# A change to a kernel

A Trainium2 kernel in raw Bass. Each change is traced through the code before it is run; then its result is given, and at the end why.

## The inputs

From the reference program:

~~~python
D_MODEL = 1024
BATCH = 1
SEQ = 1024
DEPTH = 1
CHUNK = 64
HG_HEADS = 4
HG_DK = 128
HG_DV = 128
HG_QK_W = HG_HEADS * HG_DK
HG_V_W = HG_HEADS * HG_DV
ATT_HEADS = 8
ATT_KV_HEADS = 2
ATT_GROUP = ATT_HEADS // ATT_KV_HEADS
ATT_DH = 64
ATT_Q_W = ATT_HEADS * ATT_DH
ATT_KV_W = ATT_KV_HEADS * ATT_DH
WINDOW = 128
WINDOW_CHUNKS = WINDOW // CHUNK
MIX_W = HG_V_W + ATT_Q_W
IN_WIDTHS = (HG_QK_W, HG_QK_W, HG_V_W, HG_V_W, ATT_Q_W, ATT_KV_W, ATT_KV_W)
IN_DIM = sum(IN_WIDTHS)
IN_SPLITS = tuple(sum(IN_WIDTHS[:i + 1]) for i in range(len(IN_WIDTHS) - 1))
N_BUCKETS = 32
MAX_DISTANCE = 128
N_GROUPS = 4
EXPERTS_PER_GROUP = 8
N_EXPERTS = N_GROUPS * EXPERTS_PER_GROUP
TOP_K = 2
D_EXPERT = 512
EXPERT_BLOCK = 256
ALPHA = (2.0 * DEPTH) ** 0.25
BETA = (8.0 * DEPTH) ** -0.25
EPS = 1e-5
kernel_name = "hybrid_hgrn2_swa_sink_hmoe_block"
_drawn_inputs = setup_inputs
def setup_inputs(seed: int = 0) -> dict:
    key = jax.random.key(seed)
    ks = jax.random.split(key, 24)
    L, D = DEPTH, D_MODEL
    def nrm(k, shape, scale):
        return jax.random.normal(k, shape, jnp.float32) * scale
    col_scale = jnp.concatenate([
        jnp.ones((2 * HG_QK_W,), jnp.float32), jnp.full((HG_V_W,), BETA, jnp.float32),
        jnp.ones((HG_V_W + ATT_Q_W + ATT_KV_W,), jnp.float32), jnp.full((ATT_KV_W,), BETA, jnp.float32)])
    return {
        "x": nrm(ks[0], (BATCH, SEQ, D), 1.0),
        "c": nrm(ks[1], (BATCH, D), 1.0),
        "w_in": nrm(ks[2], (L, D, IN_DIM), D ** -0.5) * col_scale,
        "b_in": nrm(ks[3], (L, IN_DIM), 0.02),
        "w_out": nrm(ks[4], (L, MIX_W, D), MIX_W ** -0.5) * BETA,
        "hg_lower": nrm(ks[5], (L + 1, HG_QK_W), 1.0),
        "hg_norm": 1.0 + nrm(ks[6], (L, HG_DV), 0.02),
        "attn_sinks": nrm(ks[7], (L, ATT_HEADS), 0.5),
        "rel_bias": nrm(ks[8], (N_BUCKETS, ATT_HEADS), 0.5),
        "ada_w": nrm(ks[9], (L, D, 6 * D), 0.5 * D ** -0.5),
        "ada_b": nrm(ks[10], (L, 6 * D), 0.02),
        "ln1_g": 1.0 + nrm(ks[11], (L, D), 0.02),
        "ln1_b": nrm(ks[12], (L, D), 0.02),
        "ln2_g": 1.0 + nrm(ks[13], (L, D), 0.02),
        "ln2_b": nrm(ks[14], (L, D), 0.02),
        "w_group": nrm(ks[15], (L, D, N_GROUPS), D ** -0.5),
        "b_group": nrm(ks[16], (L, N_GROUPS), 0.01),
        "w_sub": nrm(ks[17], (L, D, N_EXPERTS), D ** -0.5),
        "b_sub": nrm(ks[18], (L, N_EXPERTS), 0.01),
        "w1": nrm(ks[19], (L, N_EXPERTS, D, D_EXPERT), D ** -0.5),
        "w3": nrm(ks[20], (L, N_EXPERTS, D, D_EXPERT), D ** -0.5) * BETA,
        "w2": nrm(ks[21], (L, N_EXPERTS, D_EXPERT, D), D_EXPERT ** -0.5) * BETA,
    }
def setup_inputs(seed=0):
    import zlib
    import numpy as np
    out = dict(_drawn_inputs(seed))
    spreads = {}
    factors = {'b_in': 8.0,
     'hg_lower': 8.0,
     'hg_norm': 38.069,
     'attn_sinks': 64.0,
     'rel_bias': 8.0,
     'ada_b': 7.154,
     'ln1_g': 7.925,
     'ln1_b': 8.016,
     'ln2_g': 7.618,
     'ln2_b': 7.876,
     'b_group': 64.0,
     'b_sub': 64.0,
     'w_group': 5.041,
     'w_sub': 5.306,
     'w1': 4.964,
     'w3': 4.593,
     'w2': 4.613}
    for name, (base, spread) in spreads.items():
        noise = np.random.default_rng([zlib.crc32(name.encode()), seed]).standard_normal(out[name].shape)
        drawn = base * np.exp(spread * noise) if base else spread * noise
        out[name] = __import__('jax').numpy.asarray(drawn.astype(out[name].dtype))
    for name, factor in factors.items():
        out[name] = (out[name] * factor).astype(out[name].dtype)
    return out
~~~

## The kernel

This version passes the check below. Parts that the changes do not touch are left out, as marked.

~~~python
from contextlib import ExitStack
import numpy as np
import concourse.bass as bass
from concourse import mybir
P = 128
D = 1024
T = 1024
KD = D // P
NT = T // P
CHUNK = 64
HEADS = 4
HALF = 512
UNITS = HEADS * 2
LEVELS = [32, 16, 8, 4, 2, 1]
AH = 8
KVH = 2
GRP = 4
DH = 64
BAND = 192
DIFFS = 320
NG = 4
EPG = 8
DE = 512
BLK = 64
NE = 32
MAX_BLOCKS = 2 * T // BLK + NE
MAX_EXPERT = T // BLK
ALPHA = 2.0 ** 0.25
EPS = 1e-5
NEG = -1.0e30
SLOT = 4096
OUTS = [((1, 1024, 1024), "float32")]
def block_kernel(nc, x, c, w_in, b_in_row, b_in_cols, w_out, hg_lower_cols, hg_norm, attn_sinks, rel_bias,
# ... lines 34 to 36 left out
    ALU, ACT, AX = mybir.AluOpType, mybir.ActivationFunctionType, mybir.AxisListType
    ctx = ExitStack()
    with ctx:
        def sb(name, shape, dt=f32):
            return ctx.enter_context(nc.sbuf_tensor(name, shape, dt))
        def sem(name):
            return ctx.enter_context(nc.semaphore(name))
# ... lines 44 to 46 left out
        cf = sb("cf", [P, 2 * P + MAX_BLOCKS + MAX_EXPERT + NT])
# ... lines 48 to 55 left out
        def slot(s):
            return ring[:, s * SLOT:(s + 1) * SLOT]
# ... lines 58 to 65 left out
        def part(n):
            cut[0] += n
            assert cut[0] <= 17792, cut[0]
            return area[:, cut[0] - n:cut[0]]
# ... lines 70 to 105 left out
        before = part(9 * NE).rearrange("p (t e) -> p t e", t=9)
# ... lines 107 to 120 left out
        def bit(*shape):
            n = int(np.prod(shape))
            at[0] += n
            assert at[0] <= 1024
            v = small[:, at[0] - n:at[0]]
            if len(shape) == 2:
                v = v.rearrange("p (a b) -> p a b", a=shape[0])
            return v
        stats = bit(2, 12)
        mv = bit(2, 2)
        rstd = bit(2, 1)
        lowc = bit(2, HEADS)
        lowd = bit(HEADS)
        lb, oml = bit(HEADS), bit(HEADS)
        bcols = bit(22)
        nbcols = bit(22)
        norm, eps = bit(1), bit(1)
        rel_src = bit(AH)
# ... lines 139 to 165 left out
        ps = ctx.enter_context(nc.psum_tensor("ps", [P, 8 * 512], f32))
        def bank(b, n=1):
            return ps[:, b * 512:(b + n) * 512]
        diffs_d = nc.dram_tensor("diffs_d", [P, AH, DIFFS], f32).ap()
        gates_d = nc.dram_tensor("gates_d", [2, D], f32).ap()
        n2_d = nc.dram_tensor("n2_d", [T, D], f32).ap()
        y_d = nc.dram_tensor("y_d", [2 * T + BLK, D], f32).ap()
        piece_in = [sem(f"piece_in{s}") for s in range(5)]
        consts_in, cols_in, rows_in, x_in = sem("consts_in"), sem("cols_in"), sem("rows_in"), [sem(f"x_in{t}") for t in range(NT)]
        set_up, filled = sem("set_up"), sem("filled")
        cond_in, cond_e, cond_ready = sem("cond_in"), sem("cond_e"), sem("cond_ready")
        xn_ready, xt_done, xt_evac = sem("xn_ready"), sem("xt_done"), sem("xt_evac")
        ada_summed, mod_done, mod_taken, mod_read, row_out = sem("ada_summed"), sem("mod_done"), sem("mod_taken"), sem("mod_read"), sem("row_out")
        lowexp = sem("lowexp")
        rel_rows, trep_done, trep_read, diffs_out, bias_in, bias_ready = (
            sem("rel_rows"), sem("trep_done"), sem("trep_read"), sem("diffs_out"), sem("bias_in"), sem("bias_ready"))
        v_done, v_evac = sem("v_done"), sem("v_evac")
        z_done, z_act, z_dve, z_sig, q_dec = (sem(n) for n in ("z_done", "z_act", "z_dve", "z_sig", "q_dec"))
        var_ready, rstd_ready, rms_ready = sem("var_ready"), sem("rstd_ready"), sem("rms_ready")
        o_scaled = sem("o_scaled")
        h_ready, xv_evac = sem("h_ready"), sem("xv_evac")
        row_ready, sa_clear = sem("row_ready"), sem("sa_clear")
        s_done, s_shift, p_exp, p_ready, pt_done, pt_evac, o_done, o_evac, sa_read = (sem(n) for n in (
            "s_done", "s_shift", "p_exp", "p_ready", "pt_done", "pt_evac", "o_done", "o_evac", "sa_read"))
        f_ready, lf_ready, scanned, e_in, e_out, x_ready, gram_done, gram_read = (sem(n) for n in (
            "f_ready", "lf_ready", "scanned", "e_in", "e_out", "x_ready", "gram_done", "gram_read"))
        dec_out, kd_in, kd_out, kd_ready, kdt_done, kdt_evac, u_done, st_ready, ho_done, sq_ready, ms_done, head_out = (
            sem(n) for n in ("dec_out", "kd_in", "kd_out", "kd_ready", "kdt_done", "kdt_evac", "u_done", "st_ready",
                             "ho_done", "sq_ready", "ms_done", "head_out"))
        mix_done, mix_read, xr_in, r_in, n2_ready, n2_out, t2_done, t2_evac, rt_done, rt_read = (
            sem("mix_done"), sem("mix_read"), [sem("xr_in0"), sem("xr_in1")], sem("r_in"), sem("n2_ready"),
            [sem("n2_out0"), sem("n2_out1")], sem("t2_done"), sem("t2_evac"), sem("rt_done"), sem("rt_read"))
        rexp_in, rexp_out, onehots, ranked, slots_ready, table_done, table_ready, plan_ready, rows_ready = (sem(n) for n in (
            "rexp_in", "rexp_out", "onehots", "ranked", "slots_ready", "table_done", "table_ready", "plan_ready", "rows_ready"))
        w1_in, w3_in, w2_in = ([sem(f"{n}_in{b}") for b in range(2)] for n in ("w1", "w3", "w2"))
        pick_ready = sem("pick_ready")
        xg_in, xg_t, xT_evac = sem("xg_in"), sem("xg_t"), sem("xT_evac")
        gu_done = [sem("gu_done0"), sem("gu_done1")]
        hid_ready, ht_evac = [sem("hid_ready0"), sem("hid_ready1")], [sem("ht_evac0"), sem("ht_evac1")]
        silu_out, ht_done, y_done, y_scaled, y_out = (sem(n) for n in ("silu_out", "ht_done", "y_done", "y_scaled", "y_out"))
        blocks_out, ys_in = sem("blocks_out"), [sem(f"ys_in{t}") for t in range(NT)]
        fin_rows, x2_scaled = sem("fin_rows"), sem("x2_scaled")
        nmr_ready, applied, gained, fin_ready, fin_out = (sem(n) for n in ("nmr_ready", "applied", "gained", "fin_ready", "fin_out"))
        v_chain, a_chain, p_chain = sem("v_chain"), sem("a_chain"), sem("p_chain")
        held = {0: ["ada0", "kv", "wo0"], 1: ["ada1", "aq", "hq"], 2: ["ada2", "hi", "hg"],
                3: ["ada3", "ada4", "ada6", "ada8", "ada10", "hf", "wo1"], 4: ["ada5", "ada7", "ada9", "ada11"]}
        place = {n: (s, i + 1) for s, names in held.items() for i, n in enumerate(names)}
        W_COL = {"hq": 0, "hf": 512, "hi": 1024, "hg": 1536, "aq": 2048, "kv": 2560}
        Z0 = 10
        Z_ALL = Z0 + 3 * UNITS
        W1, W3, W2 = (1, 3), (2, 4), (0, 5)
        def arrived(eng, name):
            s, n = place[name]
            eng.wait_ge(piece_in[s], 16 * n)
        def view(name, n=512):
            return slot(place[name][0])[:, 0:KD * n].rearrange("p (k f) -> p k f", k=KD)
        def halves(buf, w):
            v = buf.rearrange("p (n two w) -> p n two w", two=2, w=w)
            return v[:, :, 0, :], v[:, :, 1, :]
        w_in_v = w_in[0].rearrange("(p k) n -> p k n", p=P)
        ada_v = ada_w[0].rearrange("(p k) n -> p k n", p=P)
        block = ctx.enter_context(nc.Block())
        @block.sync
        def _(sp):
            def load(name, src, dst):
                s, n = place[name]
                sp.dma_start(dst, src).then_inc(piece_in[s], 16)
            def load_ada(n):
                load(f"ada{n}", ada_v[:, :, n * 512:(n + 1) * 512], view(f"ada{n}"))
            def load_z(name, n=512):
                load(name, w_in_v[:, :, W_COL[name]:W_COL[name] + n], view(name, n))
            for n in range(4):
                for t in (2 * n, 2 * n + 1):
                    sp.dma_start(xin[t], x[0, t * P:(t + 1) * P, :]).then_inc(x_in[t], 16)
                load_ada(n)
            sp.wait_ge(ada_summed, 1)
            load_z("kv", 256)
            sp.wait_ge(ada_summed, 2)
            load_z("aq")
            sp.wait_ge(ada_summed, 3)
            load_z("hi")
            sp.wait_ge(ada_summed, 4)
            load_ada(4)
            sp.wait_ge(xn_ready, NT)
            load_ada(5)
            for n in range(6, 12):
                sp.wait_ge(ada_summed, n - 1)
                load_ada(n)
            sp.wait_ge(z_done, Z0)
            load_z("hq")
            sp.wait_ge(ada_summed, 11)
            load_z("hf")
            sp.wait_ge(v_done, NT)
            load_z("hg")
            load("wo0", w_out[0, 0:512, :].rearrange("(m p) n -> p m n", p=P), slot(0).rearrange("p (m n) -> p m n", m=4))
            sp.wait_ge(z_done, Z_ALL - 2)
            wo1 = slot(3).rearrange("p (m n) -> p m n", m=4)
            for g in range(KVH):
                rows = w_out[0, 512 + g * 256:768 + g * 256, :].rearrange("(j p) n -> p j n", p=DH)
                sp.dma_start(wo1[g * DH:(g + 1) * DH, :, :], rows).then_inc(piece_in[3], 16)
            def load_gate_up(b, e):
                sp.dma_start(slot(W1[b]), w1[0][e].rearrange("o (p k) f -> (o p) (k f)", p=P)).then_inc(w1_in[b], 16)
                sp.dma_start(slot(W3[b]), w3[0][e].rearrange("o (p k) f -> (o p) (k f)", p=P)).then_inc(w3_in[b], 16)
            def load_down(b, e):
                sp.dma_start(slot(W2[b]).rearrange("p (k f) -> p k f", k=4),
                             w2[0][e].rearrange("o (k p) f -> (o p) k f", p=P)).then_inc(w2_in[b], 16)
            sp.wait_ge(z_done, Z_ALL)
            load_gate_up(0, slice(0, 1))
            sp.wait_ge(mix_done, NT)
            load_down(0, slice(0, 1))
            load_gate_up(1, slice(1, 2))
            load_down(1, slice(1, 2))
            sp.wait_ge(plan_ready, 1)
            with sp.Fori(1, NE // 2) as i:
                for b in range(2):
                    e = i * 2 + b
                    last = sp.value_load(bendi[0:1, bass.ds(e - 2, 1)], min_val=1, max_val=MAX_BLOCKS)
                    sp.wait_ge(gu_done[1], last)
                    load_gate_up(b, bass.ds(e, 1))
                    sp.wait_ge(y_done, last)
                    load_down(b, bass.ds(e, 1))
        @block.gpsimd
        def _(pool):
            nc.gpsimd.memset(ones[:], 1.0).then_inc(set_up, 1)
            nc.gpsimd.memset(keep[:], 1.0).then_inc(filled, 1)
            nc.gpsimd.memset(slot_tok[:, MAX_BLOCKS:], 0).then_inc(set_up, 1)
            nc.gpsimd.memset(eps, EPS)
            nc.gpsimd.memset(mean[:], 1.0 / P).then_inc(set_up, 1)
            pool.wait_ge(filled, 1)
            nc.gpsimd.memset(keep[:].rearrange("p (c s) -> p c s", s=CHUNK)[:, :, 0:1], 0.0).then_inc(set_up, 1)
            pool.wait_ge(set_up, 4)
            pool.wait_ge(trep_read, AH)
            pool.dma_start(diffs_d, trep).then_inc(diffs_out, 16)
            pool.wait_ge(diffs_out, 16)
            skewed = bass.AP(tensor=diffs_d.tensor, offset=P - 1, ap=[[AH * DIFFS - 1, P], [DIFFS, AH], [1, BAND]])
            pool.dma_start(bias, skewed).then_inc(bias_in, 16)
# ... lines 302 to 306 left out
            def gather():
                nc.gpsimd.indirect_dma_start(
                    out=xg[0:BLK, :], out_offset=None, in_=n2_d,
                    in_offset=bass.IndirectOffsetOnAxis(ap=pick[0:BLK, 0:1], axis=0)).then_inc(xg_in, 16)
# ... lines 311 to 318 left out
            with pool.Fori(0, total) as j:
                pool.wait_ge(xg_t, j + 1)
                nc.gpsimd.tensor_copy(pick[0:BLK], slot_tok[0:BLK, bass.ds(j + 1, 1)]).then_inc(pick_ready, 1)
                pool.wait_ge(pick_ready, picks)
                pool.reg_add(picks, picks, 1)
                gather()
            pool.wait_ge(blocks_out, 1)
            for t in range(NT):
                for ch, buf in enumerate((ya, yb)):
                    nc.gpsimd.indirect_dma_start(
                        out=buf[t], out_offset=None, in_=y_d,
                        in_offset=bass.IndirectOffsetOnAxis(ap=yrowi[:, ch, t:t + 1], axis=0)).then_inc(ys_in[t], 16)
            for t in range(NT):
                pool.wait_ge(gained, t + 1)
                nc.gpsimd.tensor_tensor(ya[t], ya[t], b2, ALU.add).then_inc(fin_ready, 1)
        @block.scalar
        def _(act):
            n_link = [0]
            def link(ins):
                n_link[0] += 1
                ins.then_inc(a_chain, 1)
                act.wait_ge(a_chain, n_link[0])
            n_norm = [0]
            def root(s):
                n_norm[0] += 1
                act.wait_ge(var_ready, n_norm[0])
                link(nc.scalar.activation(rstd[:, s, :], mv[:, s, 1:2], ACT.Ln, bias=eps))
                nc.scalar.activation(rstd[:, s, :], rstd[:, s, :], ACT.Exp, scale=-0.5).then_inc(rstd_ready, 1)
            def evac_x(t):
                act.wait_ge(xt_done, t + 1)
                nc.scalar.activation(hT[:, 0:4, t * P:(t + 1) * P],
                                     bank(4 + 2 * (t % 2)).rearrange("p (k t) -> p k t", k=4), ACT.Copy).then_inc(xt_evac, 1)
            def sigmoid(z, col, dst, sem_out):
                act.wait_ge(z_done, z + 1)
                nc.scalar.activation(dst, bank(z % 2), ACT.Exp, bias=nbcols[:, col:col + 1], scale=-1.0).then_inc(z_act, 1)
                act.wait_ge(z_act, z + 1)
                link(nc.scalar.activation(dst, dst, ACT.Ln, bias=ones[:, 0:1]))
                nc.scalar.activation(dst, dst, ACT.Exp, scale=-1.0).then_inc(sem_out, 1)
            nc.scalar.preload_act_table_set("natural_log_exp_and_others")
            act.dma_start(cond[:], c.rearrange("o (p k) -> (o p) k", p=P)).then_inc(cond_in, 16)
            act.dma_start(cf[:], c_f32).then_inc(consts_in, 16)
            act.dma_start(wide_masks, c_masks).then_inc(consts_in, 16)
            act.dma_start(onehot[0:32, :], c_onehot).then_inc(consts_in, 16)
            for kind in (0, 1, 3, 4):
                act.dma_start(adac[:, kind, :], ada_b[0, kind * D:(kind + 1) * D].rearrange("(p k) -> p k", p=P)).then_inc(cols_in, 16)
            act.dma_start(bcols, b_in_cols).then_inc(cols_in, 16)
            act.dma_start(lowc, hg_lower_cols.rearrange("p (r h) -> p r h", r=2)).then_inc(cols_in, 16)
            act.dma_start(norm, hg_norm[0].rearrange("(p o) -> p o", o=1)).then_inc(cols_in, 16)
            act.dma_start(sink, attn_sinks.broadcast_to([P, AH])).then_inc(rows_in, 16)
            act.dma_start(hirow, b_in_row[:, 0:HALF].broadcast_to([P, HALF])).then_inc(rows_in, 16)
            act.dma_start(carry, b_in_row[:, HALF:640].broadcast_to([P, P])).then_inc(rows_in, 16)
            act.dma_start(rel_src[0:32], rel_bias).then_inc(rows_in, 16)
            for i, kind in enumerate((2, 5)):
                act.dma_start(adarow[0:1, i * D:(i + 1) * D], ada_b[0:1, kind * D:(kind + 1) * D]).then_inc(rows_in, 16)
            act.wait_ge(set_up, 4)
            act.wait_ge(cond_in, 16)
            link(nc.scalar.activation(ecols[:, 0, :], cond[:], ACT.Exp, scale=-1.0))
            link(nc.scalar.activation(ecols[:, 0, :], ecols[:, 0, :], ACT.Ln, bias=ones[:, 0:1]))
            nc.scalar.activation(ecols[:, 0, :], ecols[:, 0, :], ACT.Exp, scale=-1.0).then_inc(cond_e, 1)
            for t in range(3):
                root(t % 2)
            act.wait_ge(lowexp, 1)
            nc.scalar.activation(lowc, lowc, ACT.Exp).then_inc(lowexp, 1)
            for t in range(NT):
                evac_x(t)
                if t + 3 < NT:
                    root((t + 3) % 2)
            act.wait_ge(mod_taken, 2)
            act.wait_ge(xt_evac, NT)
            for k in range(4):
                last = nc.scalar.activation(hT[:, k, :], hT[:, k, :], ACT.Identity, bias=modc[:, 0, k:k + 1], scale=modc[:, 1, k:k + 1])
            last.then_inc(h_ready, 1)
            for z in range(Z0):
                act.wait_ge(z_done, z + 1)
                half = z % 2
                dst = kT[:, half * HALF:(half + 1) * HALF] if z < 2 else mixT[:, 4 + (z - 2) // 2, half * HALF:(half + 1) * HALF]
                col = 20 if z < 2 else 16 + (z - 2) // 2
                nc.scalar.activation(dst, bank(z % 2), ACT.Identity, bias=bcols[:, col:col + 1]).then_inc(z_act, 1)
            def attn_exp(n):
                act.wait_ge(s_shift, n + 1)
                lo = CHUNK if n < 2 else 0
                v = sa_all[n % 2][:, 64:].rearrange("p (h k) -> p h k", h=GRP)[:, :, lo:]
                nc.scalar.activation(v, v, ACT.Exp)
                nc.scalar.activation(esink[:, n % 2, :], esink[:, n % 2, :], ACT.Exp).then_inc(p_exp, 1)
            def attn_evac(n):
                i, g = n // 2, n % 2
                act.wait_ge(pt_done, n + 1)
                last = nc.scalar.activation(pto, bank(4), ACT.Copy)
                if i:
                    last = nc.scalar.activation(ptp[CHUNK:P, :], bank(5)[CHUNK:P, 0:GRP * CHUNK], ACT.Copy)
                last.then_inc(pt_evac, 1)
            def attn_out(n):
                i, g = n // 2, n % 2
                act.wait_ge(o_done, n + 1)
                nc.scalar.activation(mixT[g * DH:(g + 1) * DH, 4:8, i * P:(i + 1) * P],
                                     bank(4)[g * DH:(g + 1) * DH, :].rearrange("p (j t) -> p j t", j=GRP),
                                     ACT.Copy).then_inc(o_evac, 1)
            def exp_level(u, lv):
                act.wait_ge(e_in, 6 * u + lv + 1)
                nc.scalar.activation(ebuf[lv % 2], ebuf[lv % 2], ACT.Exp).then_inc(e_out, 1)
            def gate_z(n):
                period, which = n // 3, n % 3
                h, half = period // 2, period % 2
                dst = (sg, qbuf[period % 2], mixT[:, h, half * HALF:(half + 1) * HALF])[which]
                if which == 0 and period:
                    act.wait_ge(f_ready, period)
                if which == 1 and period >= 2:
                    act.wait_ge(gram_read, 7 * (period - 1))
                sigmoid(Z0 + n, (4, 0, 12)[which] + h, dst, z_sig)
            act.wait_ge(row_out, 16 * 4)
            for n in range(16):
                attn_exp(n)
                if n >= 2:
                    attn_evac(n - 2)
                    attn_out(n - 2)
            for n in (14, 15):
                attn_evac(n)
                attn_out(n)
            def rms_root(u):
                act.wait_ge(ms_done, u + 1)
                link(nc.scalar.activation(rms, bank(7), ACT.Ln, bias=eps))
                nc.scalar.activation(rms, rms, ACT.Exp, scale=-0.5).then_inc(rms_ready, 1)
            for period in range(UNITS + 1):
                u = period - 1
                for part3 in range(3):
                    n = 3 * period + part3
                    if 1 <= n <= 3 * UNITS:
                        gate_z(n - 1)
                    if u < 0:
                        continue
                    if part3 == 0:
                        act.wait_ge(f_ready, u + 1)
                        nc.scalar.activation(ebuf[1], fbuf, ACT.Ln).then_inc(lf_ready, 1)
                        act.wait_ge(scanned, u + 1)
                        if u:
                            act.wait_ge(ho_done, u)
                            act.wait_ge(st_ready, u)
                        nc.scalar.activation(qdec, bcum, ACT.Exp)
                        nc.scalar.activation(eblast, bcum.rearrange("p (c s) -> p c s", s=CHUNK)[:, :, CHUNK - 1:CHUNK].rearrange("p c o -> p (c o)"),
                                             ACT.Exp).then_inc(dec_out, 1)
                        exp_level(u, 0)
                        act.wait_ge(kd_in, u + 1)
                        nc.scalar.activation(kdec, kdec, ACT.Exp).then_inc(kd_out, 1)
                        exp_level(u, 1)
                        if u:
# ... lines 464 to 500 left out
            act.wait_ge(rexp_in, 1)
            nc.scalar.activation(gexp, gexp, ACT.Exp).then_inc(rexp_out, 1)
            act.wait_ge(rexp_in, 2)
            nc.scalar.activation(ex, ex, ACT.Exp).then_inc(rexp_out, 1)
            for dst, src in ((g2, ln2_g), (b2, ln2_b)):
                act.dma_start(dst, src.broadcast_to([P, D])).then_inc(fin_rows, 16)
# ... lines 507 to 511 left out
            def evac_block(count):
                act.wait_ge(xg_t, count)
                for k in range(KD):
                    last = nc.scalar.activation(xT[:, k * BLK:(k + 1) * BLK], bank(0)[:, k * BLK:(k + 1) * BLK],
                                                ACT.Identity, bias=modc[:, 3, k:k + 1], scale=modc[:, 4, k:k + 1])
                last.then_inc(xT_evac, 1)
# ... lines 518 to 535 left out
                    root(t % 2)
                if t:
                    act.wait_ge(nmr_ready, t)
                    nc.scalar.activation(ya[t - 1], ya[t - 1], ACT.Identity, bias=nmr[:, (t - 1) % 2, :],
                                         scale=rstd[:, (t - 1) % 2, :]).then_inc(applied, 1)
            for t in range(NT):
                act.wait_ge(fin_ready, t + 1)
                act.dma_start(out[0, t * P:(t + 1) * P, :], ya[t]).then_inc(fin_out, 16)
            act.wait_ge(fin_out, 16 * NT)
        @block.vector
        def _(dve):
            n_link = [0]
            def link(ins):
                n_link[0] += 1
                ins.then_inc(v_chain, 1)
                dve.wait_ge(v_chain, n_link[0])
            V = nc.vector
            n_norm = [0]
            def normalise(src, dst, s, done=None):
                V.bn_stats(stats[:, s, 0:6], src[:, 0:512])
                link(V.bn_stats(stats[:, s, 6:12], src[:, 512:1024]))
                V.bn_aggr(mv[:, s, :], stats[:, s, :]).then_inc(var_ready, 1)
                n_norm[0] += 1
                dve.wait_ge(var_ready, n_norm[0])
                dve.wait_ge(rstd_ready, n_norm[0])
                ins = V.tensor_scalar(dst, src, mv[:, s, 0:1], rstd[:, s, :], ALU.subtract, ALU.mult)
                if done is None:
                    link(ins)
                else:
                    ins.then_inc(done, 1)
            def norm_stats(t):
                dve.wait_ge(x_in[t], 16)
                V.bn_stats(stats[:, t % 2, 0:6], xin[t][:, 0:512])
                link(V.bn_stats(stats[:, t % 2, 6:12], xin[t][:, 512:1024]))
                V.bn_aggr(mv[:, t % 2, :], stats[:, t % 2, :]).then_inc(var_ready, 1)
                n_norm[0] += 1
            def norm_apply(t):
                dve.wait_ge(rstd_ready, t + 1)
                if t >= 2:
                    dve.wait_ge(xt_done, t - 1)
                V.tensor_scalar(xn[t % 2], xin[t], mv[:, t % 2, 0:1], rstd[:, t % 2, :], ALU.subtract, ALU.mult).then_inc(xn_ready, 1)
                dve.wait_ge(xn_ready, t + 1)
            def ada_sum(n):
                arrived(dve, f"ada{n}")
                if n >= 2:
                    dve.wait_ge(mod_done, n - 1)
                a, w = acc[n % 2], view(f"ada{n}")
                link(V.tensor_scalar(a, w[:, 0, :], cond[:, 0:1], None, ALU.mult))
                for k in range(1, KD):
                    ins = V.scalar_tensor_tensor(a, w[:, k, :], cond[:, k:k + 1], a, ALU.mult, ALU.add)
                    if k < KD - 1:
                        link(ins)
                ins.then_inc(ada_summed, 1)
            def take_row(r):
                dve.wait_ge(mod_done, (5, 6, 11, 12)[r])
                if r:
                    dve.wait_ge(row_out, 16 * r)
                V.tensor_copy(rowbuf, bank(3)).then_inc(row_ready, 1)
            def evac_x(t):
                dve.wait_ge(xt_done, t + 1)
                V.tensor_copy(hT[:, 4:8, t * P:(t + 1) * P], bank(5 + 2 * (t % 2)).rearrange("p (k t) -> p k t", k=4)).then_inc(xv_evac, 1)
            def take_mod(n):
                kind, half = n // 2, n % 2
                dve.wait_ge(mod_done, n + 1)
                link(V.tensor_tensor(acc[half].rearrange("p (g k) -> p g k", k=KD),
                                     bank(2 + half).rearrange("p (g k) -> p g k", k=KD),
                                     ident[:, half * 64:(half + 1) * 64, None].broadcast_to([P, 64, KD]), ALU.mult))
                V.tensor_reduce(mods[:, half, :], acc[half].rearrange("p (g k) -> p k g", k=KD), AX.X, ALU.add).then_inc(ada_summed, 1)
                if half:
                    dve.wait_ge(ada_summed, n + 1)
                    link(V.tensor_tensor(modc[:, kind, :], mods[:, 0, :], mods[:, 1, :], ALU.add))
                    V.scalar_tensor_tensor(modc[:, kind, :], modc[:, kind, :], float(kind), adac[:, kind, :], ALU.add, ALU.add).then_inc(mod_taken, 1)
            dve.wait_ge(cond_in, 16)
            dve.wait_ge(cond_e, 1)
            link(V.tensor_tensor(cond[:], cond[:], ecols[:, 0, :], ALU.mult))
            V.tensor_copy(cond_wide, cond[:, :, None].broadcast_to([P, KD, P])).then_inc(cond_ready, 1)
            norm_stats(0)
            norm_stats(1)
            for t in range(2):
                dve.wait_ge(var_ready, t + 1)
                norm_apply(t)
                if t == 0:
                    norm_stats(2)
            dve.wait_ge(cols_in, 16 * 7)
            link(V.tensor_tensor(lowd, lowc[:, 0, :], lowc[:, 1, :], ALU.max))
            V.tensor_tensor(lowc, lowc, lowd[:, None, :].broadcast_to([P, 2, HEADS]), ALU.subtract).then_inc(lowexp, 1)
            dve.wait_ge(lowexp, 2)
            link(V.tensor_tensor(lowd, lowc[:, 0, :], lowc[:, 1, :], ALU.add))
            link(V.reciprocal(lowd, lowd))
            link(V.tensor_tensor(lb, lowc[:, 0, :], lowd, ALU.mult))
            link(V.tensor_scalar(oml, lb, -1.0, 1.0, ALU.mult, ALU.add))
            link(V.tensor_scalar(nbcols, bcols, -1.0, None, ALU.mult))
            for n in range(4):
                take_mod(n)
                for t in (2 * n, 2 * n + 1):
                    evac_x(t)
                    if t + 3 < NT:
                        norm_stats(t + 3)
                    if t + 2 < NT:
                        dve.wait_ge(var_ready, t + 3)
                        norm_apply(t + 2)
                if n == 0:
                    dve.wait_ge(rows_in, 16 * 6)
                    dve.wait_ge(consts_in, 16 * 3)
                    V.tensor_copy(masks[:], wide_masks)
                    V.tensor_copy(relb[0:32, :].rearrange("b (h m) -> b h m", h=AH),
                                  rel_src[0:32, :, None].broadcast_to([32, AH, P])).then_inc(rel_rows, 1)
                elif n < 3:
                    for h in range(4 * n - 4, 4 * n):
                        dve.wait_ge(trep_done, h + 1)
                        V.tensor_copy(trep[:, h, :], bank(h % 2)[:, 0:DIFFS]).then_inc(trep_read, 1)
            dve.wait_ge(mod_taken, 2)
            dve.wait_ge(xv_evac, NT)
            for k in range(4, KD):
                ins = V.tensor_scalar(hT[:, k, :], hT[:, k, :], modc[:, 1, k:k + 1], modc[:, 0, k:k + 1], ALU.mult, ALU.add)
            ins.then_inc(h_ready, 1)
            dve.wait_ge(bias_in, 16)
            V.memset(bias[0:CHUNK, :, P:BAND], NEG)
            V.memset(bias[CHUNK:P, :, 0:CHUNK], NEG).then_inc(bias_ready, 1)
            row = 0
            for n in range(4, 12):
                ada_sum(n)
                if n in (4, 5, 10, 11):
                    take_row(row)
                    row += 1
            V.memset(sa_all[0][:, 0:64], 0.0)
            V.memset(sa_all[1][:, 0:64], 0.0).then_inc(sa_clear, 1)
            V.scalar_tensor_tensor(modc[:, 3, :], bank(2)[:, 3 * KD:4 * KD], 0.0, adac[:, 3, :], ALU.add, ALU.add)
            V.scalar_tensor_tensor(modc[:, 4, :], bank(2)[:, 4 * KD:5 * KD], 1.0, adac[:, 4, :], ALU.add, ALU.add).then_inc(mod_read, 1)
            dve.wait_ge(sa_clear, 1)
            dve.wait_ge(bias_ready, 1)
            def attn_shift(n):
                i, g = n // 2, n % 2
                lo = CHUNK if i == 0 else 0
                v = sa_all[n % 2][:, 64:].rearrange("p (h k) -> p h k", h=GRP)[:, :, lo:]
                src = bank(2, 2).rearrange("p (h k) -> p h k", h=GRP)[:, :, lo:BAND]
                dve.wait_ge(s_done, n + 1)
                if n >= 2:
                    dve.wait_ge(pt_done, n - 1)
                V.scalar_tensor_tensor(v, src, DH ** -0.5, bias[:, g * GRP:(g + 1) * GRP, lo:], ALU.mult, ALU.add).then_inc(sa_read, 1)
                dve.wait_ge(sa_read, n + 1)
                link(V.tensor_reduce(mx[:, n % 2, :], v, AX.X, ALU.max))
                link(V.tensor_tensor(mx[:, n % 2, :], mx[:, n % 2, :], sink[:, g * GRP:(g + 1) * GRP], ALU.max))
                V.tensor_tensor(v, v, mx[:, n % 2, :, None].broadcast_to([P, GRP, BAND - lo]), ALU.subtract)
                V.tensor_tensor(esink[:, n % 2, :], sink[:, g * GRP:(g + 1) * GRP], mx[:, n % 2, :], ALU.subtract).then_inc(s_shift, 1)
            def attn_divide(n):
                i = n // 2
                lo = CHUNK if i == 0 else 0
                v = sa_all[n % 2][:, 64:].rearrange("p (h k) -> p h k", h=GRP)[:, :, lo:]
                dve.wait_ge(p_exp, n + 1)
                link(V.tensor_reduce(sums[:, n % 2, :], v, AX.X, ALU.add))
                link(V.tensor_tensor(sums[:, n % 2, :], sums[:, n % 2, :], esink[:, n % 2, :], ALU.add))
                link(V.reciprocal(rden[:, n % 2, :], sums[:, n % 2, :]))
                V.tensor_tensor(v, v, rden[:, n % 2, :, None].broadcast_to([P, GRP, BAND - lo]), ALU.mult).then_inc(p_ready, 1)
            def level_exponent(u, lv):
                w = LEVELS[lv]
                lo, hi = halves(bcum, w)
                elo, ehi = halves(ebuf[lv % 2], w)
                ref = lo[:, :, w - 1:w].broadcast_to([P, HALF // (2 * w), w])
                if lv == 1:
                    dve.wait_ge(scanned, u + 1)
                V.tensor_tensor(elo, ref, lo, ALU.subtract)
                V.tensor_tensor(ehi, hi, ref, ALU.subtract).then_inc(e_in, 1)
            def level_factors(u, lv):
                w = LEVELS[lv]
                klo, _ = halves(kbuf, w)
                _, qhi = halves(qbuf[u % 2], w)
                elo, ehi = halves(ebuf[lv % 2], w)
                xlo, xhi = halves(xbuf[lv % 2], w)
                dve.wait_ge(e_out, 6 * u + lv + 1)
                if lv >= 2:
                    dve.wait_ge(gram_done, 7 * u + lv)
                V.tensor_tensor(xlo, klo, elo, ALU.mult)
                V.tensor_tensor(xhi, qhi, ehi, ALU.mult).then_inc(x_ready, 1)
            def take_gram(u, s):
                dve.wait_ge(gram_done, 7 * u + s + 1)
                g = bank(4 + s % 2)
                sc = score.rearrange("p (i t) -> p i t", i=4)
# ... lines 714 to 724 left out
            def gate_z(n):
                z, ph, phalf = Z0 + n, n // 6, (n // 3) % 2
                dst = qbuf[phalf] if n % 3 == 1 else mixT[:, ph, phalf * HALF:(phalf + 1) * HALF]
                col = (0 if n % 3 == 1 else 12) + ph
                dve.wait_ge(z_sig, n + 1)
                V.scalar_tensor_tensor(dst, bank(z % 2), bcols[:, col:col + 1], dst, ALU.add, ALU.mult).then_inc(z_dve, 1)
            for i in range(NT):
                attn_shift(2 * i)
# ... lines 733 to 740 left out
            def head_norm(u):
                dve.wait_ge(rms_ready, u + 1)
                dve.wait_ge(z_dve, 2 * u + 2)
                g = mixT[:, u // 2, (u % 2) * HALF:(u % 2 + 1) * HALF]
                V.tensor_tensor(rms, rms, bank(6), ALU.mult).then_inc(o_scaled, 1)
                dve.wait_ge(o_scaled, u + 1)
                V.scalar_tensor_tensor(g, g, norm[:, 0:1], rms, ALU.mult, ALU.mult).then_inc(head_out, 1)
# ... lines 748 to 760 left out
            for period in range(UNITS + 1):
                u = period - 1
                h = u // 2
                for part3 in range(3):
# ... lines 765 to 769 left out
                    if part3 == 0:
                        dve.wait_ge(z_sig, 3 * u + 1)
                        link(V.tensor_scalar(fbuf, sg, oml[:, h:h + 1], lb[:, h:h + 1], ALU.mult, ALU.add))
                        V.tensor_scalar(kbuf, fbuf, -1.0, 1.0, ALU.mult, ALU.add).then_inc(f_ready, 1)
                        dve.wait_ge(lf_ready, u + 1)
# ... lines 775 to 778 left out
                        V.tensor_tensor(kdec.rearrange("p (c s) -> p c s", s=CHUNK),
                                        b3[:, :, CHUNK - 1:CHUNK].broadcast_to([P, 8, CHUNK]), b3, ALU.subtract).then_inc(kd_in, 1)
                        dve.wait_ge(f_ready, u + 1)
                        level_exponent(u, 1)
# ... lines 783 to 814 left out
            def take_logits(t):
# ... lines 816 to 818 left out
                link(V.tensor_copy(gpad[:, t, 0:NG], lg[:, t, 0:NG]))
                link(V.max(gmax[:, t, :], gpad[:, t, :]))
                link(V.max_index(gidx[:, t, :], gmax[:, t, :], gpad[:, t, :]))
                link(V.tensor_copy(gsel[:, t:t + 1], gidx[:, t, 0:1]))
# ... lines 823 to 826 left out
                link(V.tensor_reduce(e8[:, t, :], pt, AX.X, ALU.add))
                link(V.max(emax[:, t, :], e8[:, t, :]))
                link(V.max_index(eix[:, t, :], emax[:, t, :], e8[:, t, :]))
            V.memset(before[:, 0, :], 0.0)
# ... lines 831 to 849 left out
            take_logits(NT - 1)
            V.tensor_tensor(gexp, lg[:, :, 0:NG], gmax[:, :, 0:1].broadcast_to([P, NT, NG]), ALU.subtract).then_inc(rexp_in, 1)
            V.tensor_tensor(ex, emax[:, :, 1], emax[:, :, 0], ALU.subtract).then_inc(rexp_in, 1)
            for ch in range(2):
                link(V.tensor_copy(eidx[:, ch, :], eix[:, :, ch]))
# ... lines 855 to 867 left out
            link(V.tensor_reduce(nblk, counted, AX.X, ALU.add))
            link(V.tensor_scalar(nblk, nblk, 1.0, None, ALU.max))
            link(V.tensor_tensor_scan(bend, ones[:, 0:NE], nblk, 0.0, ALU.mult, ALU.add))
            link(V.tensor_tensor_scan(cend, ones[:, 0:NE], cnt, 0.0, ALU.mult, ALU.add))
            link(V.tensor_tensor(bstart, bend, nblk, ALU.subtract))
            link(V.tensor_tensor(cend, cend, cnt, ALU.subtract))
            link(V.scalar_tensor_tensor(shift, bstart, float(BLK), cend, ALU.mult, ALU.subtract))
            link(V.tensor_tensor(pos, bank(0)[:, 0:NT * NE].rearrange("p (t e) -> p t e", t=NT),
                                 cend[:, None, :].broadcast_to([P, NT, NE]), ALU.add))
# ... lines 877 to 889 left out
            link(V.tensor_copy(rowf, bitsi[:]))
            link(V.tensor_tensor(slotf, slotf, rowf, ALU.subtract))
            link(V.tensor_scalar(blkf, slotf, 1.0 / BLK, None, ALU.mult))
            flat = (lambda v: v.rearrange("p c t -> p (c t)"))
# ... lines 894 to 904 left out
            V.tensor_copy(slot_tok[0:BLK, 0:MAX_BLOCKS], bank(2)[0:BLK, 0:MAX_BLOCKS]).then_inc(table_ready, 1)
            link(V.scalar_tensor_tensor(padding[0:1], nblk[0:1], float(BLK), cnt[0:1], ALU.mult, ALU.subtract))
            link(V.tensor_tensor(blkcmp[0:1], iota[0:1, :, None].broadcast_to([1, MAX_BLOCKS, NE]),
                                 bend[0:1, None, :].broadcast_to([1, MAX_BLOCKS, NE]), ALU.is_ge))
            link(V.tensor_tensor(blkcmp[0:1], blkcmp[0:1], padding[0:1, None, :].broadcast_to([1, MAX_BLOCKS, NE]), ALU.mult))
            link(V.tensor_reduce(row0f[0:1], blkcmp[0:1], AX.X, ALU.add))
            link(V.scalar_tensor_tensor(row0f[0:1], iota[0:1], float(BLK), row0f[0:1], ALU.mult, ALU.subtract))
            V.tensor_copy(row0i[0:1], row0f[0:1]).then_inc(rows_ready, 1)
            dve.wait_ge(rexp_out, 2)
            link(V.tensor_reduce(psel, gexp, AX.X, ALU.add))
            link(V.tensor_scalar(den, ex, 1.0, None, ALU.add))
            link(V.tensor_tensor(den, den, psel, ALU.mult))
            link(V.reciprocal(wa, den))
            link(V.tensor_tensor(wb, wa, ex, ALU.mult))
            dve.wait_ge(fin_rows, 16 * 4)
# ... lines 920 to 938 left out
            def combine(t):
                f, s = ya[t], t % 2
                dve.wait_ge(ys_in[t], 32)
                link(V.scalar_tensor_tensor(f, f, wa[:, t:t + 1], x2[:, t, :], ALU.mult, ALU.add))
                link(V.scalar_tensor_tensor(f, yb[t], wb[:, t:t + 1], f, ALU.mult, ALU.add))
                V.bn_stats(stats[:, s, 0:6], f[:, 0:512])
                link(V.bn_stats(stats[:, s, 6:12], f[:, 512:1024]))
                if t >= 2:
                    dve.wait_ge(applied, t - 1)
                V.bn_aggr(mv[:, s, :], stats[:, s, :]).then_inc(var_ready, 1)
                n_norm[0] += 1
            def deviation(t):
                s = t % 2
                dve.wait_ge(rstd_ready, n_norm[0] - (t < NT - 1))
                V.scalar_tensor_tensor(nmr[:, s, :], mv[:, s, 0:1], -1.0, rstd[:, s, :], ALU.mult, ALU.mult).then_inc(nmr_ready, 1)
            def gain(t):
                dve.wait_ge(applied, t + 1)
                V.tensor_tensor(ya[t], ya[t], g2, ALU.mult).then_inc(gained, 1)
# ... lines 957 to 965 left out
        def _(pe):
            M = nc.tensor.matmul
            def transposes(src, dst, n, step):
                v = src.rearrange("p (d k) -> p k d", k=step)
                for k in range(n):
                    last = nc.tensor.transpose(dst[:, k * P:(k + 1) * P], v[:, k, :], ident)
                return last
            def transpose_x(t):
                pe.wait_ge(xn_ready, t + 1)
                if t >= 2:
                    pe.wait_ge(xt_evac, t - 1)
                    pe.wait_ge(xv_evac, t - 1)
                transposes(xn[t % 2], bank(4 + 2 * (t % 2), 2), KD, KD).then_inc(xt_done, 1)
# ... lines 979 to 993 left out
            def product_mod(n):
                if n == 0:
                    pe.wait_ge(cond_ready, 1)
                arrived(pe, f"ada{n}")
                if n >= 2:
                    pe.wait_ge(ada_summed, n - 1)
                for k in range(KD):
                    last = M(bank(2 + n % 2), lhsT=cond_wide[:, k, :], rhs=view(f"ada{n}")[:, k, :], start=(k == 0), stop=(k == KD - 1))
                last.then_inc(mod_done, 1)
            def bias_row(h):
                if h >= 2:
                    pe.wait_ge(trep_read, h - 1)
                M(bank(h % 2)[:, 0:DIFFS], lhsT=relb[0:32, h * P:(h + 1) * P], rhs=onehot[0:32, :], start=True, stop=True).then_inc(trep_done, 1)
            for n in range(4):
                product_mod(n)
                if n == 0:
                    pe.wait_ge(consts_in, 16 * 3)
                    pe.wait_ge(set_up, 4)
                transpose_x(2 * n)
                transpose_x(2 * n + 1)
                if n in (1, 2):
                    pe.wait_ge(rows_in, 16 * 6)
                    pe.wait_ge(rel_rows, 1)
                    for h in range(4 * n - 4, 4 * n):
# ... lines 1018 to 1021 left out
            def z_free(z):
                if z >= 2:
                    pe.wait_ge(z_act, z - 1)
                    turn = z - 2 - Z0
                    if turn >= 1:
                        pe.wait_ge(z_dve, 2 * (turn // 3) + turn % 3)
            def z_steps(z, stationary, half, ks):
                for k in ks:
                    last = M(bank(z % 2), lhsT=stationary[:, k], rhs=hT[:, k, half * HALF:(half + 1) * HALF],
                             start=(k == 0), stop=(k == KD - 1))
                if ks[-1] == KD - 1:
                    last.then_inc(z_done, 1)
# ... lines 1034 to 1046 left out
            def attn_scores(n):
                i, g = n // 2, n % 2
                pe.wait_ge(z_act, Z0)
                if n:
                    pe.wait_ge(sa_read, n)
                base, lo = g * DH, (CHUNK if i == 0 else 0)
                for j in range(GRP):
                    last = M(bank(2, 2)[:, j * 256 + lo:j * 256 + BAND],
                             lhsT=mixT[base:base + DH, 4 + j, i * P:(i + 1) * P],
                             rhs=kT[base:base + DH, i * P - CHUNK + lo:(i + 1) * P], start=True, stop=True)
                last.then_inc(s_done, 1)
# ... lines 1058 to 1070 left out
            def attn_values(n):
                i, g = n // 2, n % 2
                pe.wait_ge(pt_evac, n + 1)
                pe.wait_ge(v_evac, i + 1)
                base = g * DH
                o = bank(4)[base:base + DH, :]
                last = M(o, lhsT=vtok[:, i, 512 + base:512 + base + DH], rhs=pto, start=True, stop=(i == 0))
                if i:
                    last = M(o.rearrange("p (j t) -> p j t", j=GRP)[:, :, 0:CHUNK],
                             lhsT=vtok[CHUNK:P, i - 1, 512 + base:512 + base + DH],
                             rhs=ptp[CHUNK:P, :].rearrange("p (j t) -> p j t", j=GRP), start=False, stop=True)
                last.then_inc(o_done, 1)
# ... lines 1083 to 1101 left out
            def decayed_keys(u):
                pe.wait_ge(kd_ready, u + 1)
                if u:
                    pe.wait_ge(st_ready, u)
                for i in range(4):
                    last = nc.tensor.transpose(bank(2)[:, i * P:(i + 1) * P], kdec[:, i * P:(i + 1) * P], ident)
                last.then_inc(kdt_done, 1)
            def state_updates(u):
                h, half = u // 2, u % 2
                pe.wait_ge(kdt_evac, u + 1)
                for cc in range(8):
                    i, r = cc // 2, (cc % 2) * CHUNK
                    last = M(bank(2 + cc % 2)[:, i * P:(i + 1) * P], lhsT=kdT[r:r + CHUNK, i * P:(i + 1) * P],
                             rhs=vtok[r:r + CHUNK, half * 4 + i, h * P:(h + 1) * P], start=True, stop=True)
                last.then_inc(u_done, 1)
# ... lines 1117 to 1131 left out
            def mean_square(u):
                if u:
                    pe.wait_ge(rms_ready, u)
                pe.wait_ge(sq_ready, u + 1)
                M(bank(7), lhsT=mean[:], rhs=sq, start=True, stop=True).then_inc(ms_done, 1)
# ... lines 1137 to 1193 left out
            def transpose_norm(t):
                pe.wait_ge(n2_ready, t + 1)
                if t:
                    pe.wait_ge(t2_evac, t)
                transposes(rbuf[t % 2], bank(4, 2), KD, KD).then_inc(t2_done, 1)
            def route(t):
                pe.wait_ge(t2_evac, t + 1)
                pe.wait_ge(r_in, 16 * 7)
                if t >= 2:
                    pe.wait_ge(rt_read, t - 1)
                for k in range(KD):
                    last = M(bank(6 + t % 2)[:, 0:36], lhsT=h2T[t % 2][:, k * P:(k + 1) * P], rhs=wr[:, k, :],
                             start=(k == 0), stop=(k == KD - 1))
                last.then_inc(rt_done, 1)
# ... lines 1208 to 1237 left out
            def transpose_tokens():
                v = xg[0:BLK, :].rearrange("p (d k) -> p k d", k=KD)
                for k in range(KD):
                    last = nc.tensor.transpose(bank(0)[:, k * BLK:(k + 1) * BLK], v[:, k, :], ident[0:BLK, 0:BLK])
                last.then_inc(xg_t, 1)
# ... lines 1243 to 1300 left out
def kernel(**inputs):
# ... lines 1302 to 1314 left out
    given["w_out"] = np.ascontiguousarray(inputs["w_out"])
    given["hg_lower_cols"] = np.ascontiguousarray(low.reshape(2, HEADS, P).transpose(2, 0, 1).reshape(P, 2 * HEADS))
    for k in ("hg_norm", "attn_sinks", "rel_bias", "ada_w", "ada_b", "ln1_g", "ln1_b", "ln2_g", "ln2_b", "w_group",
              "b_group", "w_sub", "b_sub", "w1", "w3", "w2"):
# ... lines 1319 to 1322 left out
    for name, a in given.items():
        arrays[f"in_{name}"] = a
        args.append(nc.dram_tensor(f"in_{name}", a.shape, mybir.dt.from_np(a.dtype), kind="ExternalInput").ap())
    args.append(nc.dram_tensor("out_0", OUTS[0][0], mybir.dt.float32, kind="ExternalOutput").ap())
# ... lines 1327 to 1330 left out
~~~

## The check

Each version is built for the chip and then run in the instruction-level simulator with its race detector on. The run must end, and the outputs must be finite and agree with the reference within bounds. A version can fail by a data race, a semaphore race, a deadlock, NaN or inf, wrong values, a read of memory that it has not written, or a refusal by the build. The simulator fills memory that was never written with NaN and refuses most reads of bytes that still belong to an earlier tile.

## Change 1, to the kernel above

~~~diff
--- before.py
+++ after.py
@@ -237,6 +237,8 @@
             for n in range(4):
                 for t in (2 * n, 2 * n + 1):
                     sp.dma_start(xin[t], x[0, t * P:(t + 1) * P, :]).then_inc(x_in[t], 16)
+                if n == 1:
+                    sp.wait_ge(rows_in, 16 * 6)
                 load_ada(n)
             sp.wait_ge(ada_summed, 1)
             load_z("kv", 256)
@@ -377,8 +379,7 @@
             nc.scalar.activation(ecols[:, 0, :], ecols[:, 0, :], ACT.Exp, scale=-1.0).then_inc(cond_e, 1)
             for t in range(3):
                 root(t % 2)
-            act.wait_ge(lowexp, 1)
-            nc.scalar.activation(lowc, lowc, ACT.Exp).then_inc(lowexp, 1)
+            act.wait_ge(cols_in, 16 * 7)
             for t in range(NT):
                 evac_x(t)
                 if t + 3 < NT:
@@ -393,6 +394,9 @@
                 half = z % 2
                 dst = kT[:, half * HALF:(half + 1) * HALF] if z < 2 else mixT[:, 4 + (z - 2) // 2, half * HALF:(half + 1) * HALF]
                 col = 20 if z < 2 else 16 + (z - 2) // 2
+                if z == 1:
+                    act.wait_ge(lowexp, 1)
+                    nc.scalar.activation(lowc, lowc, ACT.Exp).then_inc(lowexp, 1)
                 nc.scalar.activation(dst, bank(z % 2), ACT.Identity, bias=bcols[:, col:col + 1]).then_inc(z_act, 1)
             def attn_exp(n):
                 act.wait_ge(s_shift, n + 1)
@@ -594,8 +598,20 @@
             def evac_x(t):
                 dve.wait_ge(xt_done, t + 1)
                 V.tensor_copy(hT[:, 4:8, t * P:(t + 1) * P], bank(5 + 2 * (t % 2)).rearrange("p (k t) -> p k t", k=4)).then_inc(xv_evac, 1)
+            def lower_bounds():
+                dve.wait_ge(cols_in, 16 * 7)
+                link(V.tensor_tensor(lowd, lowc[:, 0, :], lowc[:, 1, :], ALU.max))
+                V.tensor_tensor(lowc, lowc, lowd[:, None, :].broadcast_to([P, 2, HEADS]), ALU.subtract).then_inc(lowexp, 1)
+                dve.wait_ge(lowexp, 2)
+                link(V.tensor_tensor(lowd, lowc[:, 0, :], lowc[:, 1, :], ALU.add))
+                link(V.reciprocal(lowd, lowd))
+                link(V.tensor_tensor(lb, lowc[:, 0, :], lowd, ALU.mult))
+                link(V.tensor_scalar(oml, lb, -1.0, 1.0, ALU.mult, ALU.add))
+                link(V.tensor_scalar(nbcols, bcols, -1.0, None, ALU.mult))
             def take_mod(n):
                 kind, half = n // 2, n % 2
+                if n == 1:
+                    dve.wait_ge(cols_in, 16 * 7)
                 dve.wait_ge(mod_done, n + 1)
                 link(V.tensor_tensor(acc[half].rearrange("p (g k) -> p g k", k=KD),
                                      bank(2 + half).rearrange("p (g k) -> p g k", k=KD),
@@ -616,15 +632,6 @@
                 norm_apply(t)
                 if t == 0:
                     norm_stats(2)
-            dve.wait_ge(cols_in, 16 * 7)
-            link(V.tensor_tensor(lowd, lowc[:, 0, :], lowc[:, 1, :], ALU.max))
-            V.tensor_tensor(lowc, lowc, lowd[:, None, :].broadcast_to([P, 2, HEADS]), ALU.subtract).then_inc(lowexp, 1)
-            dve.wait_ge(lowexp, 2)
-            link(V.tensor_tensor(lowd, lowc[:, 0, :], lowc[:, 1, :], ALU.add))
-            link(V.reciprocal(lowd, lowd))
-            link(V.tensor_tensor(lb, lowc[:, 0, :], lowd, ALU.mult))
-            link(V.tensor_scalar(oml, lb, -1.0, 1.0, ALU.mult, ALU.add))
-            link(V.tensor_scalar(nbcols, bcols, -1.0, None, ALU.mult))
             for n in range(4):
                 take_mod(n)
                 for t in (2 * n, 2 * n + 1):
@@ -649,6 +656,7 @@
             for k in range(4, KD):
                 ins = V.tensor_scalar(hT[:, k, :], hT[:, k, :], modc[:, 1, k:k + 1], modc[:, 0, k:k + 1], ALU.mult, ALU.add)
             ins.then_inc(h_ready, 1)
+            lower_bounds()
             dve.wait_ge(bias_in, 16)
             V.memset(bias[0:CHUNK, :, P:BAND], NEG)
             V.memset(bias[CHUNK:P, :, 0:CHUNK], NEG).then_inc(bias_ready, 1)
~~~

### Trace

1. Hunks, in order.
- Sync: `sp.wait_ge(rows_in, 16 * 6)` goes between the `xin[3]` load and `load_ada(1)`.
- Scalar, before the `evac_x` loop: the wait on `lowexp` and the Exp of `lowc` leave; `act.wait_ge(cols_in, 16 * 7)` arrives.
- Scalar, z loop: at `z == 1`, the wait on `lowexp` and the Exp of `lowc`.
- Vector: new `lower_bounds()` holding the removed block (`lowd`, `lowc`, `lb`, `oml`, `nbcols`).
- Vector, `take_mod`: at `n == 1`, a wait for `cols_in` 112.
- Vector, before the n loop: the block leaves, with its waits on `cols_in` 112 and `lowexp` 2.
- Vector, after the `h_ready` increment: the call `lower_bounds()`.

2. Can the sync wait be met? `rows_in` gets 16 each from `sink`, `hirow`, `carry`, `rel_src[0:32]` and two `adarow` pieces, which is 96. The scalar queue issues all six before its first wait, `act.wait_ge(set_up, 4)`. None of them needs anything from sync. The x tiles 0 to 3 and `ada0` are issued before the new wait, so it only delays `ada1` and what follows. `piece_in` counts keep their order per slot, since sync's own program order is unchanged.

3. Can the scalar wait for `cols_in` 112 be met? Four `adac` rows, `bcols`, `lowc` and `norm` make seven DMAs, 112, all issued earlier on that queue. This wait also covers the later `bcols[:, 20:21]` read at z = 0, formerly reached through the vector engine and `lowexp`. It covers `lowc` as well.

4. `lowexp` by hand. Vector finishes its `hT` half, enters `lower_bounds`, links `lowd`, then the subtract raises `lowexp` to 1 and vector waits for 2. Scalar finishes z = 0, then at z = 1 has `z_done` at least 2, passes `lowexp` 1, and its Exp raises it to 2. Vector then sums `lowc`. There is one producer for each threshold, and each increment is preceded by the wait that protects it. No semaphore race appears here.

5. Does that handshake close a cycle? Scalar at z = 1 needs PE's second projection. That one needs both `h_ready` increments, the vector one preceding `lower_bounds`, and the `kv` piece, which sync loads after `ada_summed` 1. `z_free` waits only for z >= 2. Banks 0 and 1 were last read by the `trep` copies at n = 1 and 2, before `lower_bounds`. Were PE to require the vector sum of `ada4` before z = 1, the engines would stop: vector reaches `ada_sum(4)` only after `lower_bounds`. The PE order of `reduce_mod` against the projections is in left-out lines, so no fault is asserted there.

6. Consumers of the moved results. `lb` and `oml` are first read by vector in `link(V.tensor_scalar(fbuf, sg, oml..., lb...))`, many instructions after the links in `lower_bounds`. `nbcols` is read by scalar in `sigmoid`, first from `gate_z(0)` after the attention loop. That loop passed `act.wait_ge(s_shift, n + 1)`, raised by vector after the linked `nbcols` write. Both are ordered. All operands have the shapes and engines they had before, and storage does not grow.

7. Which later reads did the removed early waits protect? The vector block stood just before `take_mod(0)`. For `adac`, the printed read is under `if half`, so it is first reached at n = 1 with kind 0; the added `if n == 1: dve.wait_ge(cols_in, 16 * 7)` precedes it. `adac` is closed.

8. `take_mod(0)` also has a constant operand: `ident[:, half * 64:(half + 1) * 64, None]`, with half = 0. Who writes `ident`? Its binding is in left-out lines. The printed facts are that the pool memsets fill only `ones`, `keep`, `slot_tok`, `eps` and `mean`, and that PE waits `consts_in, 16 * 3` after `product_mod(0)` and before the first `transpose_x`, whose new operand is `ident`. The `cf` buffer, loaded by `act.dma_start(cf[:], c_f32).then_inc(consts_in, 16)`, starts with room for two P-wide matrices. The evidence points firmly to `ident` lying in `cf`.

9. What orders the `cf` load before vector's read at n = 0 now? Vector's waits up to there: `cond_in` 16, `cond_e`, `x_in[0..2]`, `var_ready`, `rstd_ready`, `xn_ready`, `v_chain`, then `mod_done` 1.
- `cond_in` belongs to the DMA issued before `cf`, so it says nothing of `cf`.
- `cond_e` and `rstd_ready` follow scalar work that waits for `set_up` and `cond_in`; issuing the `cf` DMA earlier is not its completion.
- `mod_done` 1 comes from `product_mod(0)`, which waits `cond_ready` and piece `ada0` on the sync queue. PE's `consts_in` wait comes after that product.
- Vector's own `dve.wait_ge(consts_in, 16 * 3)` stands in `if n == 0`, after `take_mod(0)` and both `evac_x` calls.
None of these waits for `consts_in` or for a later DMA of the scalar queue.

10. Did the earlier text have such an edge? It waited for all seven `cols_in` DMAs, issued on the scalar queue after `cf`. The Trainium skill's DMA page says completion is not FIFO per issuing engine, so on silicon that edge is weak. It is nevertheless the only printed link by which a checker that follows queue order could connect `cf` to the read. The change removes it for n = 0. The scalar `cols_in` wait does not restore it: it comes after `cond_e` and the three `root` calls, and vector takes nothing later from scalar before its read in `take_mod(0)`. The sync wait for `rows_in` guards `ada1`, hence `mod_done` 2, which arrives only for `take_mod(1)`.

11. Would the values suffer? `ada0` is 2 MiB and must land before `mod_done` 1, while `cf` is roughly 180 KB and issued early. The bytes probably arrive in time, so NaN is unlikely; the lack of an ordering is what remains.

12. Scalar's `evac_x(0)` can now start without vector's `lowexp`. It waits `xt_done` 1, which needs `xn_ready` 1 and PE's `consts_in`. Its destination `hT` is first used there, as far as printed lines show. Nothing else arises.

13. Weighing: the handshake and the counts hold, and the deadlock question rests on unseen PE order. The first and best supported fault is vector's read of `ident` in `take_mod(0)` with no wait that covers the `cf` DMA. The forecast is a data race report, with a pass possible if `ident` is written elsewhere or an unseen line orders it.

Verdict before the run: it fails with a data race (chance of passing: 35 in 100).

### Result

The version failed with a data race.

~~~text
RaceCondition: Single-core race (core 0)
READ(cf) without proper synchronization with prior op WRITE(cf) that updates consts_in to 16, but this READ only waited on consts_in >= 0. The prior op is SDMA packets on HWDGE queue of Activation (qActDynamicHW) engines 0,1,2,3,4,5,6,7,8,9,10,11,12,13,14,15 (#1 on engine 0).
Prior Instruction I-295 : ACT DMACopy out=[dt.float32@cf_set:[[344, 128], [1, 344]]] in=[dt.float32@in_c_f32_set:[[344, 128], [1, 344]]] queue=qActDynamicHW mode=Copy oob_is_err=True cce_op=AluOpType.bypass single_packet=False ant_dge_precooked=True  update:S[consts_in]+=16
Current Instruction I-1267 : DVE TensorTensor wait:S[mod_done]>=1 out=[dt.float32@area_set+14208:[[17792, 128], [1, 512]]] in=[dt.float32@ps_set+1024:[[4096, 128], [1, 512]], dt.float32@cf_set:[[344, 128], [1, 64], [0, 8]]] op=AluOpType.mult  update:S[v_chain]++1
~~~

## Trying a fix

Steps 8 to 10 found this. I-1267 is the vector multiply of `take_mod(0)`; its `cf_set` operand is `ident`, and I-295 is the `cf` load. The read had `consts_in >= 0`. A wait for all three loads, 48, belongs in `take_mod` at `n == 0`.

~~~diff
--- before.py
+++ after.py
@@ -611,4 +611,6 @@
             def take_mod(n):
                 kind, half = n // 2, n % 2
+                if n == 0:
+                    dve.wait_ge(consts_in, 16 * 3)
                 if n == 1:
                     dve.wait_ge(cols_in, 16 * 7)
~~~

The scalar queue issues the three constant loads before its first wait, so 48 is reachable, and it covers `cf` before vector reads `ident`. Later vector reads follow in program order. The remaining risk is the moved `lowexp` handshake: a left-out projection order on PE could need `ada_sum(4)` before z = 1 and deadlock. That is the main doubt; a pass is still the likelier outcome. Chance of passing: 77 in 100.

The patched version passed the check.

The run passes, so the wait closes the reported race and the moved `lowexp` handshake completes in the simulator; the patched version was not run on a chip. It cures the fault: 48 is the full total of three loads that share one semaphore. Vector now also waits there for `wide_masks` and `onehot`, and its later `consts_in` wait is redundant. The forecast's deadlock risk was a guess at left-out PE lines.

## Why change 1 failed

A reader needs a wait that covers the load it reads. Before the change, the printed lines gave only an indirect one between the constants and `take_mod(0)`: the wait for seven later DMAs on the scalar queue, which the checker accepted. The Trainium skill's DMA page says that completion is not FIFO per issuing engine, but also that each engine's semaphore increment lands only after every earlier write from that engine. The `adac` loads cover 128 partitions and so spread over the same 16 engines as `cf`; the full 112 therefore covered `cf` by that page's rule. The change moved that wait behind the read and put nothing in its place. A chip is exposed after the change, though stale values are improbable behind the 2 MiB `ada0` load (not run).

The trace in hindsight. The forecast was right, for the right cause. Steps 8 and 9 and the lost edge of step 10 decide it and hold: step 8 inferred the place of `ident` from printed lines, its binding being left out, step 9 listed vector's waits before the read, and step 10 named the lost `cols_in` edge. Step 10 was wrong to call that edge weak on silicon: behind the full count of later DMAs on the same queue, not being FIFO leaves a gap only where the later DMAs use fewer engines than the earlier one, and here they use all 16. Step 5 left the order of PE's left-out work open. The failing run stopped before it could settle that, but the patched version keeps `lower_bounds` and the handshake at `z == 1` and passes, so no cycle lies there in the simulator. Step 11's remark on arrival times remains not run.

To carry over. When a block is moved down a queue, take each wait it carried and check every read between the old and new places, including reads of constants loaded by a different DMA. Each such read needs a wait that covers its load. The plain choice is the full completion count of that load; a later DMA on the same queue stands in for it where its own full count includes an increment from every engine that the earlier load used.
